# A change to a kernel

A Trainium2 kernel in raw Bass. Each change is traced through the code before it is run; then its result is given, and at the end why.

## The inputs

From the reference program:

~~~python
D_MODEL = 1024
BATCH = 1
SEQ = 512
DEPTH = 1
HG_HEADS = 4
HG_KDIM = 128
HG_VDIM = 128
HG_WIDTH = HG_HEADS * HG_KDIM
HG_CHUNK = 64
ATT_GROUPS = ((128, 1), (512, 4), (2048, 16))
ATT_HEADS_PER_GROUP = 4
ATT_HEAD_DIM = 128
N_ATT_HEADS = ATT_HEADS_PER_GROUP * len(ATT_GROUPS)
ATT_QKV_WIDTH = N_ATT_HEADS * ATT_HEAD_DIM
ATT_WIDTH = ATT_HEADS_PER_GROUP * ATT_HEAD_DIM
ATT_BLOCK = 128
ALIBI_MAX = 8.0
COL_WIDTHS = (HG_WIDTH, HG_WIDTH, HG_HEADS * HG_VDIM, HG_HEADS * HG_VDIM,
              ATT_QKV_WIDTH, ATT_QKV_WIDTH, ATT_QKV_WIDTH, D_MODEL, D_MODEL)
IN_COLS = sum(COL_WIDTHS)
D_FF = 2816
CONV_W = 3
N_MOD = 6
EPS = 1e-6
kernel_name = "hybrid_hgrn2_dilated_attn_convffn_adaln"
_drawn_inputs = setup_inputs
def setup_inputs(seed: int = 0) -> dict:
    key = jax.random.key(seed)
    ks = jax.random.split(key, 18)
    nrm = jax.random.normal
    f32 = jnp.float32
    D = D_MODEL
    return {
        "x": nrm(ks[0], (BATCH, SEQ, D), f32),
        "c": nrm(ks[1], (BATCH, D), f32),
        "w_ada": nrm(ks[2], (DEPTH, D, N_MOD * D), f32) * (0.5 * D ** -0.5),
        "b_ada": nrm(ks[3], (DEPTH, N_MOD * D), f32) * 0.01,
        "g_norm_mix": 1.0 + 0.02 * nrm(ks[4], (DEPTH, D), f32),
        "w_in": nrm(ks[5], (DEPTH, D, IN_COLS), f32) * D ** -0.5,
        "lb_logits": 0.1 * nrm(ks[6], (DEPTH + 1, HG_WIDTH), f32),
        "g_hg_norm": 1.0 + 0.02 * nrm(ks[7], (DEPTH, HG_HEADS, HG_VDIM), f32),
        "w_branch_a": nrm(ks[8], (DEPTH, HG_HEADS * HG_VDIM, D), f32) * (HG_HEADS * HG_VDIM) ** -0.5,
        "w_branch_b": nrm(ks[9], (DEPTH, ATT_WIDTH, D), f32) * ATT_WIDTH ** -0.5,
        "w_out": nrm(ks[10], (DEPTH, D, D), f32) * D ** -0.5,
        "g_norm_ffn": 1.0 + 0.02 * nrm(ks[11], (DEPTH, D), f32),
        "w_up": nrm(ks[12], (DEPTH, D, 2 * D_FF), f32) * D ** -0.5,
        "conv_w": nrm(ks[13], (DEPTH, CONV_W, D_FF), f32) * CONV_W ** -0.5,
        "conv_b": 0.01 * nrm(ks[14], (DEPTH, D_FF), f32),
        "w_down": nrm(ks[15], (DEPTH, D_FF, D), f32) * D_FF ** -0.5,
        "g_final": 1.0 + 0.02 * nrm(ks[16], (D,), f32),
    }
def setup_inputs(seed=0):
    import zlib
    import numpy as np
    out = dict(_drawn_inputs(seed))
    spreads = {}
    factors = {'b_ada': 3.143,
     'g_norm_mix': 4.412,
     'lb_logits': 8.0,
     'g_hg_norm': 7.074,
     'g_norm_ffn': 13.767,
     'conv_b': 39.059,
     'g_final': 8.287}
    for name, (base, spread) in spreads.items():
        noise = np.random.default_rng([zlib.crc32(name.encode()), seed]).standard_normal(out[name].shape)
        drawn = base * np.exp(spread * noise) if base else spread * noise
        out[name] = __import__('jax').numpy.asarray(drawn.astype(out[name].dtype))
    for name, factor in factors.items():
        out[name] = (out[name] * factor).astype(out[name].dtype)
    return out
~~~

## The kernel

This version passes the check below. Parts that the changes do not touch are left out, as marked.

~~~python
from contextlib import ExitStack
import numpy as np
import concourse.bass as bass
from concourse import mybir
F32 = mybir.dt.float32
F32R = mybir.dt.float32r
I8 = mybir.dt.int8
ALU = mybir.AluOpType
ACT = mybir.ActivationFunctionType
AX_X = mybir.AxisListType.X
P = 128
D = 1024
S = 512
KT = D // P
TT = S // P
HEADS = 4
# ... lines 17 to 19 left out
HW = HEADS * 128
GROUPS = ((128, 1), (512, 4), (2048, 16))
NG = len(GROUPS)
# ... lines 23 to 29 left out
PAIRS = 2 * NG
U_HQ, U_HF, U_HI = 0, 2, 4
U_PAIR = 6
U_HG = U_PAIR + 3 * PAIRS
U_GA = U_HG + 2
U_GB = U_GA + 4
U_A = U_GB + 4
U_B = U_A + 2
# ... lines 38 to 41 left out
C_HG, C_AQ = 3 * HW, 4 * HW
C_AK, C_AV = C_AQ + NG * HW, C_AQ + 2 * NG * HW
C_GATES = C_AQ + 3 * NG * HW
LEVELS = 7
SLOT_DIAG = 4
SLOT_LEVEL = 6
SLOT_HVT = 6
# ... lines 49 to 55 stand in the diff
MOD_UNITS = {}
# ... lines 57 to 62 stand in the diff
def score_banks(p):
    return 2 if p // 2 == 0 else 1
def plan_banks():
    uses, table, turn = [0] * 8, {}, {"gemm": 0, "small": 0, "rows": 0, "start": 0, "mod1": 0, "fourth": 0, "turn": 0, "out": 0}
    def use(name, pool):
        banks = {"gemm": (0, 1, 2), "small": (3, 4, 5, 6, 7), "rows": (2,), "start": (3, 4),
# ... lines 69 to 82 left out
    for u in range(U_UP):
# ... lines 84 to 89 left out
        for name in small_products(u):
            use(name, "small")
# ... lines 92 to 101 left out
def tiles_of(u):
# ... lines 103 to 105 left out
    if U_A <= u < U_OUT:
        return 4
    return 2 if u < U_OUT else 0
def small_products(u):
# ... lines 110 to 120 left out
    if u == SLOT_SS:
        names += [("ss", h) for h in range(HEADS)]
    for p in range(PAIRS):
# ... lines 124 to 127 left out
            if pair(p)[2] > 1:
                names += [("V", p, i) for i in range(2)]
            names += [("T", p, hh, j) for hh in range(2) for j in range(score_banks(p))]
# ... lines 131 to 143 stand in the diff
BANKS = plan_banks()
BLOCKS0 = [(0, 0), (1, 0), (1, 1), (2, 1), (2, 2), (3, 2), (3, 3)]
# ... lines 146 to 152 left out
def layer_kernel(nc, x, c, w_ada, b_ada, g_norm_mix, w_in, lb_logits, g_hg_norm, w_branch_a, w_branch_b, w_out,
                 g_norm_ffn, w_up, conv_w, conv_b, w_down, g_final, out):
    with ExitStack() as ctx:
        BASE = 16512
        def at(name, kb, shape, dt=F32):
            return nc.alloc_sbuf_tensor_at(name, shape, dt, offset=BASE + int(kb * KB))
# ... lines 159 to 161 left out
        raw.append(at("w_raw_2", 48, [P, 2048]))
        whi.append(at("w_hi_2", 64, [P, 2048], F32R))
        wlo.append(at("w_lo_2", 72, [P, 2048], F32R))
        h_hi = at("h_hi", 168, [P, KT, S], F32R)
        h_lo = at("h_lo", 184, [P, KT, S], F32R)
        x_in = at("x_in", 0, [P, TT, D])
        xn_in = at("xn_in", 16, [P, TT, D])
# ... lines 169 to 174 left out
        hv = at("hv", 24, [P, TT, HW])
        hv_features = at("hv_features", 104, [P, HEADS, S])
        hk_turned = at("hk_turned", 96, [P, HEADS, 2, P])
# ... lines 178 to 188 stand in the diff
        ya_lo = at("ya_lo", 48, [P, HEADS, S], F32R)
        qa = at("qa", 64, [P, 2, S])
# ... lines 191 to 194 left out
        probT = at("probT", 83, [P, 2, 7 * P])
        og = at("og", 90, [P, NG, HEADS, S])
# ... lines 197 to 202 stand in the diff
        sga = at("sga", 0, [P, KT, S])
        sgb = at("sgb", 16, [P, KT, S])
        m_hi = at("m_hi", 90, [P, KT, S], F32R)
        m_lo = at("m_lo", 32, [P, KT, S], F32R)
        x1 = at("x1", 48, [P, TT, D])
        g1_row = at("g1_row", 72, [P, D])
        g2_row = at("g2_row", 112, [P, D])
        gf_row = at("gf_row", 108, [P, D])
        xn_ffn = at("xn_ffn", 0, [P, TT, D])
# ... lines 212 to 216 left out
        xg = at("xg", 168, [P, TT, D])
        squares = at("squares", 184, [P, TT, D])
# ... lines 219 to 224 left out
        def small(name, cols, rows=P, dt=F32):
            nonlocal off
            t = at(name, off, [rows, cols], dt)
            off += -(-cols * 4 // 32) * 32 / KB
# ... lines 229 to 234 stand in the diff
        dint = at("dint", 119, [P, P], mybir.dt.int32)
        c_rows = small("c_rows", P, KT)
        vec_rows = small("vec_rows", P, N_VEC)
        conv_rows = small("conv_rows", P, 88)
        vec = small("vec", N_VEC)
        convc = small("convc", 88)
        mod = small("mod", 48)
        csig = small("csig", 8)
        csilu = small("csilu", 8)
        lbd = small("lbd", 4)
        lb = small("lb", 4)
        oml = small("oml", 4)
# ... lines 247 to 252 stand in the diff
        rstd = small("rstd", 12)
        nmax = small("nmax", 48)
        ssum = small("ssum", 48)
        mx = small("mx", 8)
        eglast = small("eglast", HEADS * NCHUNK)
        epsc = small("epsc", 1)
        mhalf = small("mhalf", 4)
# ... lines 260 to 262 left out
        def sem(name):
            return ctx.enter_context(nc.semaphore(name))
# ... lines 265 to 301 left out
        ssq_done = sem("ssq_done")
        sig_done = sem("sig_done")
# ... lines 304 to 309 stand in the diff
        wg_out, wg_in = sem("wg_out"), [sem("wg_in_even"), sem("wg_in_odd")]
        mdiff_done, wexp_done, crow_done = sem("mdiff_done"), sem("wexp_done"), sem("crow_done")
# ... lines 312 to 317 stand in the diff
        mean_last = sem("mean_last")
        y_last = {(t, half): sem(f"y_tile{t}_half{half}") for t, half in OUT_HALVES}
        x2_done, y_done, out_done = sem("x2_done"), sem("y_done"), sem("out_done")
        def claim(eng, name):
            b, n = BANKS[name]
            if n:
                eng.wait_ge(free[b], n)
            return bank[b]
        def filled(ins, name):
            ins.then_inc(full[BANKS[name][0]], 1)
        def ready(eng, name):
            b, n = BANKS[name]
            eng.wait_ge(full[b], n + 1)
            return bank[b]
        def release(ins, name):
            ins.then_inc(free[BANKS[name][0]], 1)
        def evacuated(eng, name):
            b, n = BANKS[name]
            eng.wait_ge(free[b], n + 1)
# ... lines 337 to 354 left out
        def unit_source(u):
# ... lines 356 to 362 left out
            if u < U_A:
                return cols_of(w_in, C_GATES + 256 * (u - U_GA))
            if u < U_OUT:
                w, j = (w_branch_a, u - U_A) if u < U_B else (w_branch_b, u - U_B)
# ... lines 367 to 373 left out
        def _(sp):
            def rows(dst, r0, src, n):
                sp.dma_start(dst[r0:r0 + n, :], src).then_inc(vec_in, 16)
            def load_unit(u, src, slot):
                sp.wait_ge(hi_done, u - 1)
# ... lines 379 to 384 stand in the diff
            for t in range(TT):
                sp.dma_start(x_in[:, t, :], x_tok[:, t, :]).then_inc(x_in_s[t], 16)
            def ada_half(j, half):
                ks = slice(4 * half, 4 * half + 4)
                for i in range(2):
                    sp.dma_start(ada[j][:, ks, 256 * i:256 * i + 256],
                                 cols_of(w_ada, D * i + 256 * j)[:, ks, :]).then_inc(ada_in[j][half], 16)
            def first_shares(j):
                for u in range(2):
                    sp.dma_start(raw[u][:, 512 * j:512 * j + 512].rearrange("p (k c) -> p k c", c=256),
# ... lines 395 to 412 left out
            ready(sp, ("mod1", 1))
            sp.dma_start(raw[2][:, :].rearrange("p (k c) -> p k c", c=256), unit_source(2)).then_inc(raw_in[0], 16)
# ... lines 415 to 424 stand in the diff
                    sp.dma_start(wg_dram, m_row[:, :, :]).then_inc(wg_out, 16)
                    sp.wait_ge(wg_out, 16)
                    group_rows(0)
                    ready(sp, ("mod2", max(MOD_UNITS)))
                    group_rows(1)
                if SLOT_BC + 3 < u <= SLOT_BC + 5:
                    h = u - SLOT_BC - 2
                    sp.wait_ge(ybfull_done, h - 1)
                    group_rows(h)
                if u - 1 == MOD_SLOT:
                    ready(sp, ("o", HEADS - 1))
                for n in MOD_UNITS.get(u - 1, ()):
                    if n >= MOD_FIRST + 2:
                        sp.wait_ge(part_done, n - MOD_FIRST - 1)
                    sp.dma_start(ada2[n % 2][:, :, :], cols_of(w_ada, 256 * n)).then_inc(ada2_in[n % 2], 16)
            with sp.Fori(0, FT // 2) as i:
# ... lines 441 to 444 left out
            with sp.Fori(0, FT // 4) as i:
# ... lines 446 to 448 left out
            sp.wait_ge(y_done, 1)
            sp.dma_start(out_tok[:, 0, :], x1[:, 0, :]).then_inc(out_done, 16)
            for t, half in OUT_HALVES:
                cols = slice(512 * half, 512 * half + 512)
                sp.wait_ge(y_last[t, half], 1)
                sp.dma_start(out_tok[:, t, cols], x1[:, t, cols]).then_inc(out_done, 16)
            sp.wait_ge(out_done, 16 * (1 + len(OUT_HALVES)))
        @block.gpsimd
        def _(pool):
# ... lines 458 to 495 left out
            def low_h(k):
                pool.wait_ge(h_hi_done, k + 1)
                pool.tensor_tensor(h_lo[:, k, :], h_part(k), h_hi[:, k, :].bitcast(F32),
                                   ALU.subtract).then_inc(h_lo_done[k], 1)
            def low_h2(half, k):
                pool.wait_ge(h2_hi_done, half * KT + k + 1)
                pool.tensor_tensor(h_lo[:, k, HALF[half]], h2_part(half, k), h_hi[:, k, HALF[half]].bitcast(F32),
                                   ALU.subtract).then_inc(h2_lo_done[half][1], 1)
# ... lines 504 to 516 left out
            def low_share(j, u):
# ... lines 518 to 522 left out
                pool.tensor_tensor(wlo[u][:, cols], raw[u][:, cols], whi[u][:, cols].bitcast(F32),
                                   ALU.subtract).then_inc(lo_share if j < KT // 2 - 1 else lo_done, 1)
# ... lines 525 to 556 left out
            def final_weight(t, cols):
                pool.wait_ge(x2_done, 2 * t + (2 if cols.stop == D else 1))
# ... lines 559 to 574 left out
        def _(act):
            def high_part(slot, landed):
                act.wait_ge(raw_in[slot], landed - 16)
                act.activation(whi[slot][:, :], raw[slot][:, :], ACT.Copy).then_inc(hi_done, 1)
# ... lines 579 to 594 left out
            def first_h(j):
                act.wait_ge(mod1_done, j + 1)
                for k in (2 * j, 2 * j + 1):
# ... lines 598 to 600 left out
                    release(act.activation(h_part(k), b[:, :], ACT.Identity, scale=a1[:, k:k + 1],
                                           bias=mod[:, k:k + 1]), ("xT", 0, k))
                    evacuated(act, ("xT", 0, k))
                    act.activation(h_hi[:, k, :], h_part(k), ACT.Copy).then_inc(h_hi_done, 1)
            def high_share(j, u):
                cols = slice(512 * j, 512 * j + 512)
                act.activation(whi[u][:, cols], raw[u][:, cols],
                               ACT.Copy).then_inc(hi_share if j < KT // 2 - 1 else hi_done, 1)
            act.wait_ge(consts, 1)
            evacuated(act, "cT")
# ... lines 611 to 614 left out
            for t in range(TT - 1):
                act.activation(xn_in[:, t, :], x_in[:, t, :], ACT.Copy, scale=rstd[:, t:t + 1]).then_inc(xn_done[0], 1)
# ... lines 617 to 624 left out
            def small_results(u):
                if u in (SLOT_HVT + 1, SLOT_HVT + 2):
                    for t in range(2 * (u - SLOT_HVT) - 2, 2 * (u - SLOT_HVT)):
                        b = ready(act, ("hvT", t))
                        release(act.activation(hv[:, t, :], b[:, :], ACT.Copy), ("hvT", t))
                if u == SLOT_DIAG:
                    act.wait_ge(f_done, HEADS)
                    act.activation(hp[:, :, :], hp[:, :, :], ACT.Ln).then_inc(logf_done, 1)
                if SLOT_LEVEL <= u < SLOT_LEVEL + LEVELS:
                    level_exp(u - SLOT_LEVEL)
# ... lines 635 to 643 stand in the diff
                        src, dst = (a.rearrange("p (pr two tok) -> p pr two tok", two=2, tok=P)
# ... lines 645 to 650 stand in the diff
                        release(act.activation(o_rs[:, h, :], b[:, :], ACT.Ln, scale=1.0 / 128, bias=epsc[:, :]), ("ss", h))
                    for h in range(HEADS):
                        evacuated(act, ("ss", h))
                        act.activation(o_rs[:, h, :], o_rs[:, h, :], ACT.Exp, scale=-0.5).then_inc(rs_done, 1)
                for p in range(PAIRS):
# ... lines 656 to 658 left out
                    if u == s + 2:
                        if p:
                            ready(act, ("O", p - 1, 1))
# ... lines 662 to 664 left out
                if u == SLOT_KDT:
# ... lines 666 to 676 left out
                    act.activation(m_row[:, :, :], m_row[:, :, :], ACT.Exp).then_inc(wexp_done, 1)
                if SLOT_BC < u <= SLOT_BC + HEADS:
# ... lines 679 to 692 stand in the diff
                dv = dec[:, :, :].rearrange("p h (blk pos tok) -> p (h blk) pos tok", pos=2, tok=half)
                act.wait_ge(d1_done, j + 1)
# ... lines 695 to 708 left out
            def copy_probT(p, hh):
                for j in range(score_banks(p)):
                    b = ready(act, ("T", p, hh, j))
                    n = sum(block_bank(p, i)[0] == j for i in range(len(blocks_of(p)))) * P
                    release(act.activation(probT[:, hh, 3 * P * j:3 * P * j + n], b[:, 0:n], ACT.Copy), ("T", p, hh, j))
            def scatter_o(p, hh):
                g, h0, d = pair(p)
                b = ready(act, ("O", p, hh))
                release(act.activation(og[:, g, h0 + hh, :].rearrange("p (l res) -> p res l", res=d),
                                    b[:, :].rearrange("p (res l) -> p res l", res=d), ACT.Copy), ("O", p, hh))
            def gather_row(dst, name, g):
                d = ORDER[g]
                b = ready(act, (name, g))
                release(act.activation(dst[:, g, :].rearrange("p (l res) -> p res l", res=d),
                                    b[0:HEADS, :].rearrange("p (res l) -> p res l", res=d), ACT.Copy), (name, g))
            def evacuate(u):
# ... lines 725 to 745 left out
                elif U_HG <= u < U_GA:
# ... lines 747 to 752 left out
                    for t in range(2):
                        h = 2 * (u - U_HG) + t
                        act.wait_ge(yfull_done, h + 1)
                        act.activation(ya_hi[:, h, :], yh[:, h, :], ACT.Copy).then_inc(yahi_done, 1)
# ... lines 757 to 763 left out
                elif U_B <= u < U_OUT:
                    if u == U_B:
                        act.wait_ge(yblo_done, HEADS)
                    for t in range(4):
                        f = 4 * (u - U_B) + t
                        act.wait_ge(mfull_done, f + 1)
                        act.activation(m_hi[:, f, :], sgb[:, f, :], ACT.Copy).then_inc(mhi_done, 1)
# ... lines 771 to 794 left out
            def high_pair(half, j):
                k = 2 * j
                act.wait_ge(h2_tmp_done, half * KT // 2 + j + 1)
                act.activation(h_hi[:, k, HALF[half]], h2_part(half, k), ACT.Copy).then_inc(h2_hi_done, 1)
# ... lines 799 to 805 left out
                act.activation(h_hi[:, k, HALF[half]], h2_part(half, k), ACT.Copy).then_inc(h2_hi_done, 1)
# ... lines 807 to 815 left out
            with act.Fori(0, FT // 2) as i:
# ... lines 817 to 827 left out
                for t in range(2):
                    bk, n = BANKS[f"val{t}"]
                    act.wait_ge(free[bk], i + (n + 1))
                    act.activation(act_hi[:, bass.ds(2 * i + t, 1), :].rearrange("p a s -> p (a s)"), gelu[:, t, :],
                                   ACT.Copy).then_inc(ahi_done, 1)
# ... lines 833 to 860 left out
        def _(pe):
            def mm(o, lhsT, rhs, start=True, stop=True, **kw):
                return pe.matmul(o, lhsT, rhs, start=start, stop=stop, **kw)
            def transpose(o, i):
                return pe.transpose(o, i, ident[0:i.shape[0], 0:i.shape[0]])
# ... lines 866 to 921 left out
            def first_two_tiles(u, width):
# ... lines 923 to 930 left out
                if u == U_B:
                    pe.wait_ge(yblo_done, HEADS)
# ... lines 933 to 998 left out
            def small(u):
# ... lines 1000 to 1007 left out
                if u == SLOT_DIAG:
# ... lines 1009 to 1011 left out
                    for h in range(HEADS):
                        b = claim(pe, ("diag", h))
                        for t in range(TT):
# ... lines 1015 to 1017 left out
                            else:
                                ins = mm(b[:, tok], hk[:, h, tok], hq[:, h, tok])
                        filled(ins, ("diag", h))
                if SLOT_LEVEL <= u < SLOT_LEVEL + LEVELS:
# ... lines 1022 to 1024 left out
                    for i in range(2):
                        b = claim(pe, ("lev", j, i))
                        for n in range(4):
                            h, t = 2 * i + n // 2, 2 * (n % 2)
                            ins = mm(b[:, n * P:(n + 1) * P], z[:, h, t * P:(t + 1) * P], z[:, h, (t + 1) * P:(t + 2) * P])
                        filled(ins, ("lev", j, i))
                if u == SLOT_UPD:
                    for t in range(TT):
                        evacuated(pe, ("hvT", t))
                    for c in range(NCHUNK - 1):
                        evacuated(pe, ("kdT", c))
                        b = claim(pe, ("upd", c))
                        for h in range(HEADS):
                            ins = mm(b[:, h * P:(h + 1) * P], kd[:, c, h * P:(h + 1) * P], hv[:, c, h * P:(h + 1) * P])
                        filled(ins, ("upd", c))
                if u == SLOT_O:
                    for c in range(NCHUNK - 1):
                        evacuated(pe, ("upd", c))
                    for i in range(2):
                        evacuated(pe, ("lev", LEVELS - 1, i))
                    for h in range(HEADS):
                        b = claim(pe, ("o", h))
                        for t in range(TT):
                            tok = slice(t * P, (t + 1) * P)
                            mm(b[:, tok], hv[:, t, h * P:(h + 1) * P], scT[:, h, tok], start=t == 0, stop=False,
                               skip_group_check=True)
                        for c in range(1, NCHUNK):
                            tok = slice(c * P, (c + 1) * P)
                            ins = mm(b[:, tok], st[:, c - 1, h * P:(h + 1) * P], zz[0][:, h, tok], start=False,
                                     stop=c == NCHUNK - 1, skip_group_check=True)
# ... lines 1055 to 1063 stand in the diff
                        for t in range(2):
                            evacuated(pe, ("g", s - 2, t))
                            evacuated(pe, ("g", s - 1, t))
                        scores(p)
                    if u == s + 1 and pair(p)[2] > 1:
                        for t in range(2):
                            evacuated(pe, ("g", s, t))
                        for i in range(2):
                            b = claim(pe, ("V", p, i))
# ... lines 1073 to 1075 left out
                            filled(ins, ("V", p, i))
                    if u == s + 1:
                        for hh in range(2):
                            pe.wait_ge(prob_done, 2 * p + hh + 1)
                            bb = [claim(pe, ("T", p, hh, j)) for j in range(score_banks(p))]
                            n_blocks = len(blocks_of(p))
                            for n in range(n_blocks):
                                j, col = block_bank(p, n)
                                ins = transpose(bb[j][:, col:col + P], prob[:, hh, n * P:(n + 1) * P])
                                if n == n_blocks - 1 or block_bank(p, n + 1)[0] != j:
                                    filled(ins, ("T", p, hh, j))
                    if u == s + 2:
                        if pair(p)[2] > 1:
                            for i in range(2):
                                evacuated(pe, ("V", p, i))
                        else:
                            for t in range(4):
                                evacuated(pe, ("g", s, t))
                        for hh in range(2):
                            b = claim(pe, ("O", p, hh))
                            for j in range(score_banks(p)):
                                evacuated(pe, ("T", p, hh, j))
                            blocks = blocks_of(p)
                            for n, (q, k) in enumerate(blocks):
                                first = n == 0 or blocks[n - 1][0] != q
                                last = n == len(blocks) - 1 or blocks[n + 1][0] != q
                                ins = mm(b[:, q * P:(q + 1) * P], va[:, k, hh * P:(hh + 1) * P],
                                         probT[:, hh, n * P:(n + 1) * P], first, last)
# ... lines 1104 to 1110 stand in the diff
                        filled(ins, ("kdT", t))
                if u in (SLOT_STAT, SLOT_STAT + 1):
                    name, src = (("mT", nmax), ("sT", ssum))[u - SLOT_STAT]
                    for g in range(NG):
                        b = claim(pe, (name, g))
                        for q in range(TT):
# ... lines 1117 to 1131 stand in the diff
                        ins = modulation(b, 2 * i, n, part2[n % 4])
                    filled(ins, ("mod2", u - 1))
            def growing_products(j, u):
# ... lines 1135 to 1139 left out
                if j == 0:
                    for t in range(2):
                        claim(pe, ("g", u, t))
                def both_tiles(k, w, a, stop):
                    for t in range(2):
                        o = bank[BANKS["g", u, t][0]]
                        ins = mm(o[:, :], w[:, k, t * P:(t + 1) * P], a[:, k, :], k == 0 and w is parts[0] and a is h_hi, stop,
                                 skip_group_check=True)
                        if stop:
                            filled(ins, ("g", u, t))
# ... lines 1150 to 1232 left out
        def _(dve):
# ... lines 1234 to 1286 left out
            def low_h(k):
                dve.wait_ge(h_hi_done, k + 1)
                tt(h_lo[:, k, :], h_part(k), h_hi[:, k, :].bitcast(F32), ALU.subtract).then_inc(h_lo_done[k], 1)
            def low_h2(half, k):
                dve.wait_ge(h2_hi_done, half * KT + k + 1)
                tt(h_lo[:, k, HALF[half]], h2_part(half, k), h_hi[:, k, HALF[half]].bitcast(F32),
                   ALU.subtract).then_inc(h2_lo_done[half][0], 1)
# ... lines 1294 to 1297 left out
            for j in range(KT // 2):
                pair_sums(j)
                if j == 0:
# ... lines 1301 to 1303 left out
                    tt(lbd[:, :], vec[:, LB:LB + 4], vec[:, LB + 4:LB + 8], ALU.subtract).then_inc(lbd_done, 1)
# ... lines 1305 to 1318 left out
            def small_results(u):
# ... lines 1320 to 1326 left out
                if u - 2 in MOD_UNITS:
                    units = MOD_UNITS[u - 2]
# ... lines 1329 to 1332 left out
                    release(dve.tensor_reduce(mod[:, cols], turned_sums, AX_X, ALU.add), ("mod2", u - 2))
                    evacuated(dve, ("mod2", u - 2))
                    tt(mod[:, cols], mod[:, cols], vec[:, cols], ALU.add).then_inc(mod2_done, 1)
                if u == max(MOD_UNITS) + 2:
                    dve.wait_ge(mod2_done, len(MOD_UNITS))
                    stt(a2[:, :], mod[:, 32:40], 1.0, vec[:, G_FFN:G_FFN + 8], ALU.add, ALU.mult)
                    link(ts(gp[:, 0:8], mod[:, 16:24], 1.0, None, ALU.add))
                    ts(gp[:, 8:16], mod[:, 40:48], 1.0, None, ALU.add).then_inc(gp_done, 1)
                if u == SLOT_DIAG + 1:
                    for h in range(HEADS):
                        b = ready(dve, ("diag", h))
                        release(dve.copy_predicated(scT[:, h, :], diag[:, :], b[:, :]), ("diag", h))
# ... lines 1345 to 1348 left out
                if u == SLOT_KDT:
# ... lines 1350 to 1352 left out
                    tt(dc, pc[:, :, CHUNK - 1:CHUNK].broadcast_to([P, HEADS * NCHUNK, CHUNK]), pc, ALU.subtract).then_inc(kdif_done, 1)
                if u == SLOT_KDT + 1:
                    dve.wait_ge(kdec_done, 1)
                    for t in range(TT - 1):
                        b = ready(dve, ("kdT", t))
# ... lines 1358 to 1367 stand in the diff
                        softmax_max(p, 0)
                    if u == s + 2:
                        if p:
                            ready(dve, ("O", p - 1, 1))
                        if pair(p)[2] > 1:
                            for i in range(2):
                                b = ready(dve, ("V", p, i))
                                release(dve.tensor_copy(va[:, 2 * i:2 * i + 2, :],
                                                     b[:, :].rearrange("p (res e) -> p res e", res=2)), ("V", p, i))
                        for j in range(score_banks(p)):
                            b = ready(dve, ("T", p, 0, j))
                            n = sum(block_bank(p, i)[0] == j for i in range(len(blocks_of(p)))) * P
                            release(dve.tensor_copy(probT[:, 0, 3 * P * j:3 * P * j + n], b[:, 0:n]), ("T", p, 0, j))
                    if u == s + 3:
                        g, h0, d = pair(p)
                        b = ready(dve, ("O", p, 0))
                        release(dve.tensor_copy(og[:, g, h0, :].rearrange("p (l res) -> p res l", res=d),
                                             b[:, :].rearrange("p (res l) -> p res l", res=d)), ("O", p, 0))
                if SLOT_LEVEL <= u < SLOT_LEVEL + LEVELS:
                    level_products(u - SLOT_LEVEL)
                if u == SLOT_KDT:
# ... lines 1389 to 1392 left out
                for p in range(PAIRS):
# ... lines 1394 to 1401 left out
            def level_scores(j):
                half = 1 << j
                dve.wait_ge(masks_done, j + 1)
                for i in range(2):
                    b = ready(dve, ("lev", j, i))
                    src = b[:, :].rearrange("p (n blk pos tok) -> p n blk pos tok", n=4, pos=2, tok=half)
# ... lines 1408 to 1420 left out
            def level_sums(j):
# ... lines 1422 to 1426 left out
                tt(v["d"][:, :, 0, :], total, v["p"][:, :, 0, :], ALU.subtract).then_inc(d1_done, 1)
# ... lines 1428 to 1505 left out
            def merge_groups(h):
# ... lines 1507 to 1513 left out
                tt(yb_lo[:, h, :], og[:, 0, h, :], yb_hi[:, h, :].bitcast(F32), ALU.subtract).then_inc(yblo_done, 1)
# ... lines 1515 to 1521 left out
            def evacuate(u):
# ... lines 1523 to 1536 left out
                elif u < U_PAIR:
                    for t in range(2):
                        h = 2 * (u - U_HI) + t
                        b = ready(dve, ("g", u, t))
                        src, dst = (a.rearrange("p (pr two tok) -> p pr two tok", two=2, tok=P)
# ... lines 1542 to 1559 left out
                elif u < U_GA:
                    for t in range(2):
# ... lines 1562 to 1564 left out
                        release(tt(sgt[:, h % 2, :], b[:, :], sgt[:, h % 2, :], ALU.mult), ("g", u, t))
                        evacuated(dve, ("g", u, t))
                        tt(yh[:, h, :], yh[:, h, :], sgt[:, h % 2, :], ALU.mult).then_inc(yfull_done, 1)
                    for t in range(2):
                        h = 2 * (u - U_HG) + t
                        dve.wait_ge(yahi_done, h + 1)
                        tt(ya_lo[:, h, :], yh[:, h, :], ya_hi[:, h, :].bitcast(F32), ALU.subtract).then_inc(yalo_done, 1)
                elif U_A <= u < U_B:
                    for t in range(4):
                        f = 4 * (u - U_A) + t
                        if t == 0 and u == U_A:
                            for v in range(U_GA, U_A):
                                for i in range(2):
                                    evacuated(dve, ("g", v, i))
                        b = ready(dve, ("g", u, t))
                        release(tt(sga[:, f, :], sga[:, f, :], b[:, :], ALU.mult), ("g", u, t))
                elif U_B <= u < U_OUT:
                    for t in range(4):
                        f = 4 * (u - U_B) + t
                        b = ready(dve, ("g", u, t))
                        release(tt(sgb[:, f, :], sgb[:, f, :], b[:, :], ALU.mult), ("g", u, t))
                        evacuated(dve, ("g", u, t))
                        tt(sgb[:, f, :], sgb[:, f, :], sga[:, f, :], ALU.add).then_inc(mfull_done, 1)
                        if f:
                            merged_low(f - 1)
                    if u == U_OUT - 1:
                        merged_low(KT - 1)
# ... lines 1592 to 1599 stand in the diff
                        for t in range(TT):
                            residual(0, t)
            def residual(c, t):
                gated(c, t)
                added(c, t)
            def gated(c, t):
                b = ready(dve, ("out", c, t))
                link(tt(b[:, :], b[:, :], g1_row[:, 512 * c:512 * c + 512], ALU.mult))
            def added(c, t):
                b, cols = bank[BANKS["out", c, t][0]], slice(512 * c, 512 * c + 512)
                release(tt(x1[:, t, cols], x1[:, t, cols], b[:, :], ALU.add), ("out", c, t))
            def merged_low(f):
                dve.wait_ge(mhi_done, f + 1)
                tt(m_lo[:, f, :], sgb[:, f, :], m_hi[:, f, :].bitcast(F32), ALU.subtract).then_inc(mlo_done, 1)
            def mean_square(t):
                dve.wait_ge(ssp_done, TT + t + 1)
                stt(ssq[:, TT + t:TT + t + 1], ssp[:, 4 * t + 1:4 * t + 2], 1.0 / D, mean0[:, t:t + 1], ALU.mult,
# ... lines 1617 to 1620 left out
            def last_tiles():
                dve.wait_ge(ssp_done, TT)
                link(ts(mean0[:, :], ssp[:, :].rearrange("p (t v) -> p t v", v=4)[:, :, 0], 1.0 / D, EPS, ALU.mult, ALU.add))
# ... lines 1624 to 1627 left out
                xn_again(1, slice(0, D))
# ... lines 1629 to 1646 left out
            for u in range(U_UP):
                small_results(u)
                for n in MOD_UNITS.get(u, ()):
                    dve.wait_ge(ada2_in[n % 2], 16 * ((n - MOD_FIRST) // 2 + 1))
                    if n >= MOD_FIRST + 4:
                        ready(dve, ("mod2", max(v for v in MOD_UNITS if MOD_UNITS[v][0] <= n - 4)))
                    partial_sums(ada2[n % 2], part2[n % 4][:, :])
                evacuate(u)
                if u == SLOT_KDT:
# ... lines 1656 to 1664 left out
            with dve.Fori(0, FT // 2) as i:
# ... lines 1666 to 1680 left out
                for t in range(2):
                    dve.wait_ge(ahi_done, 2 * i + t + 1)
                    hi = act_hi[:, bass.ds(2 * i + t, 1), :].rearrange("p a s -> p (a s)")
# ... lines 1684 to 1691 stand in the diff
            def first_mean(t):
                col = 2 * TT + t
                dve.wait_ge(sq_done, TT + 2 * t + 1)
                link(ts(ssq[:, col:col + 1], ssp[:, 2 * t:2 * t + 1], 1.0 / D, EPS, ALU.mult, ALU.add))
            def full_mean(t):
                col = 2 * TT + t
                dve.wait_ge(sq_done, TT + 2 * t + 2)
                stt(ssq[:, col:col + 1], ssp[:, 2 * t + 1:2 * t + 2], 1.0 / D, ssq[:, col:col + 1], ALU.mult,
# ... lines 1700 to 1705 left out
            for t in range(TT):
                for half in range(2):
                    cols = slice(512 * half, 512 * half + 512)
                    b = ready(dve, ("y", t, half))
                    link(tt(b[:, :], b[:, :], g2_row[:, cols], ALU.mult))
# ... lines 1711 to 1722 left out
def kernel(**inputs):
# ... lines 1724 to 1727 left out
    for name in _INS:
        a = np.ascontiguousarray(inputs[name])
        arrays[f"in_{name}_dram"] = a
        args.append(nc.dram_tensor(f"in_{name}_dram", a.shape, mybir.dt.from_np(a.dtype), kind="ExternalInput").ap())
    shape, dtype = _OUT
    args.append(nc.dram_tensor("out_dram", shape, mybir.dt.from_np(np.dtype(dtype)), kind="ExternalOutput").ap())
# ... lines 1734 to 1736 left out
~~~

## The check

Each version is built for the chip and then run in the instruction-level simulator with its race detector on. The run must end, and the outputs must be finite and agree with the reference within bounds. A version can fail by a data race, a semaphore race, a deadlock, NaN or inf, wrong values, a read of memory that it has not written, or a refusal by the build. The simulator fills memory that was never written with NaN and refuses most reads of bytes that still belong to an earlier tile.

## Change 1, to the kernel above

~~~diff
--- before.py
+++ after.py
@@ -49,7 +49,6 @@
 SLOT_KDT, SLOT_UPD, SLOT_O, SLOT_SS = 13, 14, 15, 16
 SLOT_STAT = U_PAIR + 3 * PAIRS + 2
 SLOT_BC = SLOT_STAT + 3
-SLOT_ROW = U_A
 MOD_FIRST = 8
 OUT_HALVES = ((1, 0), (2, 1), (1, 1), (2, 0), (3, 0), (3, 1))
 MOD_SLOT, MOD_TWICE = 17, (19, 20, 22, 23, 26)
@@ -57,6 +56,7 @@
 for _u in range(MOD_SLOT, MOD_SLOT + 11):
     _n = MOD_FIRST + sum(len(v) for v in MOD_UNITS.values())
     MOD_UNITS[_u] = tuple(range(_n, _n + (2 if _u in MOD_TWICE else 1)))
+SLOT_GATES = max(MOD_UNITS) + 3
 def pair(p):
     g = p // 2
     return g, 2 * (p % 2), ORDER[g]
@@ -131,13 +131,13 @@
         if u == s + 2:
             names += [("O", p, hh) for hh in range(2)]
     if u == SLOT_KDT:
-        names += [("kdT", t) for t in range(TT)]
+        names += [("kdT", t) for t in range(TT - 1)]
     if u == SLOT_STAT:
         names += [("mT", g) for g in range(NG)]
     if u == SLOT_STAT + 1:
         names += [("sT", g) for g in range(NG)]
-    if u in (SLOT_ROW, SLOT_ROW + 1):
-        names += [("row", u - SLOT_ROW, i) for i in range(2)]
+    if u == SLOT_GATES:
+        names.append("gates")
     if u - 1 in MOD_UNITS:
         names.append(("mod2", u - 1))
     return names
@@ -178,11 +178,13 @@
         dec = at("dec", 32, [P, HEADS, S])
         zz = [at("z0", 40, [P, HEADS, S]), at("z1", 48, [P, HEADS, S])]
         scT = at("scT", 56, [P, HEADS, S])
-        kd = at("kd", 8, [P, TT, HW])
+        kd = at("kd", 8, [P, TT - 1, HW])
         st = at("st", 16, [P, NCHUNK - 1, HW])
         o_sb = at("o_sb", 8, [P, HEADS, S])
         o_sq = at("o_sq", 48, [P, HEADS, S])
         o_rs = at("o_rs", 0, [P, HEADS, S])
+        sq_hi = at("sq_hi", 56, [P, HEADS, S], F32R)
+        sq_lo = at("sq_lo", 40, [P, HEADS, S], F32R)
         yh = at("yh", 32, [P, HEADS, S])
         sgt = at("sgt", 56, [P, 2, S])
         ya_hi = at("ya_hi", 40, [P, HEADS, S], F32R)
@@ -197,6 +199,7 @@
         m_row = at("m_row", 32, [HEADS, NG, S])
         s_row = at("s_row", 56, [HEADS, NG, S])
         wg = [at("wg_even", 114, [P, NG, S]), at("wg_odd", 84, [P, NG, S])]
+        gates_dram = nc.dram_tensor("gates", (2 * KT, P), F32, kind="Internal").ap()
         wg_dram = nc.dram_tensor("group_weights", (HEADS, NG, S), F32, kind="Internal").ap()
         yb_hi = at("yb_hi", 64, [P, HEADS, S], F32R)
         yb_lo = at("yb_lo", 76, [P, HEADS, S], F32R)
@@ -229,6 +232,7 @@
             return t
         ident = small("ident", P)
         ones = small("ones", P)
+        ones_r = small("ones_r", P, dt=F32R)
         dist0 = small("dist0", 2 * P)
         dist1 = small("dist1", P)
         dist2 = small("dist2", P)
@@ -247,6 +251,7 @@
         a1 = small("a1", 8)
         a2 = small("a2", 8)
         gp = small("gp", 16)
+        gates = small("gates", P, 2 * KT)
         ssq = small("ssq", 12)
         ssp = small("ssp", 16)
         mean0 = small("mean0", 4)
@@ -304,6 +309,7 @@
         f_done, logf_done = sem("f_done"), sem("logf_done")
         d1_done, e_done, z_done, p_done = sem("d1_done"), sem("e_done"), sem("z_done"), sem("p_done")
         eg_done, kdif_done, ke_done, kdec_done = sem("eg_done"), sem("kdif_done"), sem("ke_done"), sem("kdec_done")
+        sqhi_done, sqlo_done = sem("sqhi_done"), sem("sqlo_done")
         osq_done, rs_done, yfull_done, yahi_done, yalo_done = (
             sem("osq_done"), sem("rs_done"), sem("yfull_done"), sem("yahi_done"), sem("yalo_done"))
         nmax_done, prob_done = sem("nmax_done"), sem("prob_done")
@@ -312,6 +318,8 @@
         ybfull_done, ybhi_done, yblo_done = sem("ybfull_done"), sem("ybhi_done"), sem("yblo_done")
         mfull_done, mhi_done, mlo_done = sem("mfull_done"), sem("mhi_done"), sem("mlo_done")
         gp_done = sem("gp_done")
+        gates_done, gates_out = sem("gates_done"), sem("gates_out")
+        gate_in = [sem(f"gate_in{w}") for w in range(2)]
         conv0_done, tap_done, gelu_done, ahi_done, alo_done = (
             sem("conv0_done"), sem("tap_done"), sem("gelu_done"), sem("ahi_done"), sem("alo_done"))
         xg_done = sem("xg_done")
@@ -379,6 +387,9 @@
                 sp.wait_ge(lo_done, u - 1)
                 width = src.shape[2]
                 sp.dma_start(raw[slot][:, :].rearrange("p (k c) -> p k c", c=width), src).then_inc(raw_in[slot], 16)
+            def gate_row(w):
+                src = gates_dram[KT * w:KT * (w + 1), :].rearrange("(a k) p -> a (k p)", a=1)
+                sp.dma_start((g1_row, g2_row)[w][:, :], src.broadcast_to([P, D])).then_inc(gate_in[w], 16)
             def group_rows(h):
                 sp.dma_start(wg[h % 2][:, :, :], wg_dram[h:h + 1].broadcast_to([P, NG, S])).then_inc(wg_in[h % 2], 16)
             sp.dma_start(c_rows[:, :], c.rearrange("b (k p) -> (b k) p", p=P)).then_inc(c_in, 16)
@@ -415,10 +426,17 @@
             for u in range(U_UP):
                 if u >= 3:
                     load_unit(u, unit_source(u), u % 2)
+                if u == SLOT_GATES + 4:
+                    sp.wait_ge(gates_done, 1)
+                    sp.dma_start(gates_dram, gates[:, :]).then_inc(gates_out, 16)
+                    sp.wait_ge(gates_out, 16)
+                    ready(sp, ("O", PAIRS - 1, 1))
+                    gate_row(0)
                 if u == U_B + 2:
                     ready(sp, ("g", U_B - 1, 3))
                     sp.wait_ge(yblo_done, HEADS)
                     sp.dma_start(x1[:, :, :], x_tok).then_inc(x_again, 16)
+                    gate_row(1)
                     sp.dma_start(gf_row[:, :], g_final.rearrange("(a d) -> a d", a=1).broadcast_to([P, D])).then_inc(gf_in, 16)
                 if u == SLOT_BC + 3:
                     sp.wait_ge(crow_done, 1)
@@ -635,9 +653,6 @@
                 if u == SLOT_KDT:
                     act.wait_ge(kdif_done, 1)
                     act.activation(dec[:, :, :], dec[:, :, :], ACT.Exp).then_inc(ke_done, 1)
-                if u == SLOT_KDT + 1:
-                    b = ready(act, ("kdT", TT - 1))
-                    release(act.activation(kd[:, TT - 1, :], b[:, :], ACT.Copy), ("kdT", TT - 1))
                 if u == SLOT_O + 1:
                     for h in range(HEADS):
                         b = ready(act, ("o", h))
@@ -645,6 +660,9 @@
                                     for a in (b[:, :], o_sb[:, h, :]))
                         act.activation(dst[:, :, 0, :], src[:, :, 0, :], ACT.Copy)
                         release(act.activation(dst[:, :, 1, :], src[:, :, 1, ::-1], ACT.Copy), ("o", h))
+                    for h in range(HEADS):
+                        act.wait_ge(osq_done, h + 1)
+                        act.activation(sq_hi[:, h, :], o_sq[:, h, :], ACT.Copy).then_inc(sqhi_done, 1)
                 if u == SLOT_SS + 1:
                     for h in range(HEADS):
                         b = ready(act, ("ss", h))
@@ -679,14 +697,11 @@
                     h = u - SLOT_BC - 1
                     act.wait_ge(ybfull_done, h + 1)
                     act.activation(yb_hi[:, h, :], og[:, 0, h, :], ACT.Copy).then_inc(ybhi_done, 1)
-                if u in (SLOT_ROW + 1, SLOT_ROW + 2):
-                    w = u - SLOT_ROW - 1
-                    if w == 1:
-                        act.wait_ge(yblo_done, HEADS)
-                    for i in range(2):
-                        b = ready(act, ("row", w, i))
-                        row = (g1_row, g2_row)[w]
-                        release(act.activation(row[:, 512 * i:512 * i + 512], b[:, :], ACT.Copy), ("row", w, i))
+                if u == SLOT_GATES + 1:
+                    b = ready(act, "gates")
+                    act.activation(gates[:, :], b[0:2 * KT, 0:P], ACT.Copy).then_inc(gates_done, 1)
+                    act.wait_ge(gates_done, 1)
+                    release(act.activation(gates[:, 0:1], gates[:, 0:1], ACT.Copy), "gates")
             def level_exp(j):
                 half = 1 << j
                 pv = hp[:, :, :].rearrange("p h (blk pos tok) -> p (h blk) pos tok", pos=2, tok=half)
@@ -1055,9 +1070,11 @@
                         filled(ins, ("o", h))
                 if u == SLOT_SS:
                     for h in range(HEADS):
-                        pe.wait_ge(osq_done, h + 1)
                         b = claim(pe, ("ss", h))
-                        filled(mm(b[:, :], ones[:, :], o_sq[:, h, :]), ("ss", h))
+                        pe.wait_ge(sqhi_done, h + 1)
+                        mm(b[:, :], ones_r[:, :], sq_hi[:, h, :], True, False)
+                        pe.wait_ge(sqlo_done, h + 1)
+                        filled(mm(b[:, :], ones_r[:, :], sq_lo[:, h, :], False, True), ("ss", h))
                 for p in range(PAIRS):
                     s = U_PAIR + 3 * p + 2
                     if u == s:
@@ -1104,7 +1121,7 @@
                             filled(ins, ("O", p, hh))
                 if u == SLOT_KDT:
                     pe.wait_ge(kdec_done, 1)
-                    for t in range(TT):
+                    for t in range(TT - 1):
                         b = claim(pe, ("kdT", t))
                         for h in range(HEADS):
                             ins = transpose(b[:, h * P:(h + 1) * P], zz[1][:, h, t * P:(t + 1) * P])
@@ -1117,15 +1134,10 @@
                             col = (g * TT + q) * HEADS
                             ins = transpose(b[0:HEADS, q * P:(q + 1) * P], src[:, col:col + HEADS])
                         filled(ins, (name, g))
-                if u in (SLOT_ROW, SLOT_ROW + 1):
-                    w = u - SLOT_ROW
+                if u == SLOT_GATES:
                     pe.wait_ge(gp_done, 1)
-                    for i in range(2):
-                        b = claim(pe, ("row", w, i))
-                        for k in range(4):
-                            n = 8 * w + 4 * i + k
-                            ins = transpose(b[:, k * P:(k + 1) * P], gp[:, n:n + 1].broadcast_to([P, P]))
-                        filled(ins, ("row", w, i))
+                    b = claim(pe, "gates")
+                    filled(transpose(b[0:2 * KT, 0:P], gp[:, :]), "gates")
                 if u - 1 in MOD_UNITS:
                     b = claim(pe, ("mod2", u - 1))
                     for i, n in enumerate(MOD_UNITS[u - 1]):
@@ -1358,10 +1370,14 @@
                         release(dve.tensor_copy(kd[:, t, :], b[:, :]), ("kdT", t))
                 if u == SLOT_UPD + 1:
                     states()
+                    dve.tensor_copy(ones_r[:, :], ones[:, :])
                 if u == SLOT_O + 1:
                     for h in range(HEADS):
                         evacuated(dve, ("o", h))
                         tt(o_sq[:, h, :], o_sb[:, h, :], o_sb[:, h, :], ALU.mult).then_inc(osq_done, 1)
+                    for h in range(HEADS):
+                        dve.wait_ge(sqhi_done, h + 1)
+                        tt(sq_lo[:, h, :], o_sq[:, h, :], sq_hi[:, h, :].bitcast(F32), ALU.subtract).then_inc(sqlo_done, 1)
                 for p in range(PAIRS):
                     s = U_PAIR + 3 * p + 2
                     if u == s + 1:
@@ -1592,8 +1608,7 @@
                 elif u >= U_OUT and (u - U_OUT) % 2:
                     if u == U_OUT + 1:
                         dve.wait_ge(x_again, 16)
-                        for i in range(2):
-                            evacuated(dve, ("row", 0, i))
+                        dve.wait_ge(gate_in[0], 16)
                     if u == U_UP - 1:
                         last_tiles()
                     else:
@@ -1684,8 +1699,7 @@
                     lo = act_lo[:, bass.ds(2 * i + t, 1), :].rearrange("p a s -> p (a s)")
                     tt(lo, gelu[:, t, :], hi.bitcast(F32), ALU.subtract).then_inc(alo_done, 1)
             dve.wait_ge(gf_in, 16)
-            for i in range(2):
-                evacuated(dve, ("row", 1, i))
+            dve.wait_ge(gate_in[1], 16)
             def mean(t):
                 first_mean(t)
                 full_mean(t)
~~~

### Trace

1. Hunks in diff order:
   - `SLOT_ROW` goes. `SLOT_GATES = max(MOD_UNITS) + 3` arrives.
   - kdT products drop from four to three; the row products become one `"gates"` product in the small pool, banks 3 to 7.
   - `kd` shrinks to three tiles. `sq_hi` is placed at 56 KB and `sq_lo` at 40 KB, 8 KB each.
   - A DRAM tensor `gates` (16, 128) and small tensors `ones_r` and `gates` are added, 512 bytes a partition each.
   - New semaphores: sqhi, sqlo, gates_done, gates_out, gate_in[0..1].
   - SP gains the store of `gates` and two broadcast row loads into `g1_row` and `g2_row`.
   - ACT loses the kdT 3 and row copies, gains `sq_hi`, and gains the gates copy with a second one-column copy.
   - PE uses two F32R matmuls per ss, three kdT, and one gates transpose.
   - DVE writes `ones_r` and `sq_lo`, and waits on `gate_in` in place of row evacuations.

2. Slots. PAIRS = 6, so U_HG = 24, U_GA = 26, U_GB = 30, U_A = 34, U_B = 36, U_OUT = 38. MOD_UNITS keys run 17 to 27, so SLOT_GATES = 30. mod2 products are made at u = 18 to 28 and reduced at u = 19 to 29. `gp_done` rises in DVE `small_results(29)`. PE waits for it at 30, ACT copies at 31, SP stores at 34.

3. Is the fourth kdT needed? PE reads `kd[:, c, ...]` for c in range(NCHUNK - 1) = 0, 1, 2 and waits `evacuated(pe, ("kdT", c))` for the same three. DVE evacuates `range(TT - 1)`, the same three. Producer, evacuator and plan agree at 3, and `small_products` supplies the bank counts for all engines.

4. `sq_hi` at 56..64 lies over `scT`, which PE reads in the o products. ACT first passes `ready(act, ("o", h))` for h = 0..3, so those matmuls have completed. `sq_lo` at 40..48 lies over `z0`, also a PE operand there. DVE has passed `evacuated(dve, ("o", h))` for all four heads, which follow the same fills. Closed for both. The later tenants `sgt` and `ya_hi` come at u = 24, after ACT's `ready(act, ("ss", h))` at 17.

5. Can the ss exchange lock? At u = 16, ACT copies o 0..3 and then waits `osq_done` 1..4. DVE makes the four `o_sq`, then waits `sqhi_done` 1..4. Neither waits for PE's ss here. For h = 0 PE waits sqhi 1, then sqlo 1; for h = 3 it waits 4 and 4. A claim of ss may need V or T banks, which DVE frees later in the same `small_results`, after `sq_lo` and independently of PE's ss. No cycle.

6. Operands of ss. `ones_r` is F32R, written by DVE from `ones` at u = 15, before the `osq_done` increments at 16. PE's first ss matmul waits on `sqhi_done`, which ACT raises after `osq_done`. The Trainium skill gives the Vector queue as strict FIFO, and the increment comes from a later Vector instruction. `sq_hi` and `sq_lo` are F32R and written before their waits; `start` True then False on one bank forms one accumulation group. The high and low parts sum to the square, so the values hold.

7. Gates transpose: `gp` [128, 16] goes to `b[0:16, 0:128]`, and row n holds gate column n. `gate_row(w)` takes rows 8w..8w+7 flattened to 1024, so element n*128 + p matches the old rows. SP waits `gates_out` 16 before reading DRAM back. The DRAM order is closed.

8. `g1_row` at 72..76: `yb_hi` ends at 72 and `yb_lo` starts at 76. The tenants of lines 191 to 194 are left out. SP waits `ready(sp, ("O", PAIRS - 1, 1))`, which ends PE's attention reads. `g2_row` at 112..116 overlaps `og` (90..114) and `wg_even` (114..120); its load follows `sp.wait_ge(yblo_done, HEADS)`, after the merges. DVE's `gate_in` waits of 16 cover one DMA each.

9. Does SP at u = 34 lock? It waits `gates_done`, set at ACT u = 31. ACT at 31 first waits `ybfull_done` 2, fed by `group_rows(1)` at SP u = 32, already issued. `group_rows(3)` comes after the gates block and is wanted by ACT only at 33. No cycle.

10. The gates copy itself. ACT writes all of `gates` from PSUM and increments `gates_done` to 1. It then waits for that value and issues `release(act.activation(gates[:, 0:1], gates[:, 0:1], ACT.Copy), "gates")`. That is a second write, to column 0 of the same buffer, after the signal. SP waits `gates_done` ≥ 1 only, then runs `sp.dma_start(gates_dram, gates[:, :])`, which reads column 0. Is the second write ordered before this read?
   - The second copy increments only `free` of the gates bank, and SP's store does not wait for that.
   - `ready(sp, ("O", PAIRS - 1, 1))` stands after the store and concerns a PE product of u = 25.
   - `load_unit(34)` just before waits `hi_done` ≥ 33, hence ACT's high part of unit 32. The ACT loop that places it (within lines 807 to 815) is left out. If that part is issued before `small_results(31)`, it orders nothing; if after, it would order the copy.
   - At u = 33, `ybfull_done` 1 concerns head 0's merge and does not pass through this ACT copy.

   On the printed lines, the wait meant to protect the store is met by the first copy while a write to the same bytes is still to come. The values are identical, but an unordered write and DMA read is still a data race.

11. Other places. SBUF growth is 1 KiB; the base of the small region and lines 260 to 262 are left out, so no total can be formed. The DRAM tensor and the SBUF tensor are both named "gates"; the Trainium skill does not say whether the build minds. The gates bank is released exactly once, so later counts agree.

12. Weighing. The squares path, kdT count, row layout and waits hold. The fault found is the write of `gates[:, 0:1]` after `gates_done`, against SP's DMA read. Only the unseen place of the high part of unit 32 could order it. The forecast is a data race, with a pass next if that hidden order exists, and the shared name a smaller risk of refusal.

Verdict before the run: it fails with a data race (chance of passing: 42 in 100).

### Result

The version failed with a data race.

~~~text
RaceCondition: Single-core race (core 0)
READ(gates_148) without proper synchronization with prior op WRITE(gates_148) which is Activation instruction #216, but this READ is only synchronized with Activation instructions through #215. The current op is SDMA packets on HWDGE queue of SP (qSPDynamicHW) engines 0,1,2,3,4,5,6,7,8,9,10,11,12,13,14,15 (#89 on engine 0).
Prior Instruction I-1148 : ACT Activation wait:S[gates_done]>=1 out=[dt.float32@gates_148_set:[[128, 16], [1, 1]]] in=[dt.float32@gates_148_set:[[128, 16], [1, 1]], 0, 1, 0] func=ActivationFunctionType.Copy  update:S[bank_free3]++1
Current Instruction I-337 :  SP DMACopy wait:S[gates_done]>=1 out=[dt.float32@gates_set:[[128, 16], [1, 128]]] in=[dt.float32@gates_148_set:[[128, 16], [1, 128]]] queue=qSPDynamicHW mode=Copy oob_is_err=True cce_op=AluOpType.bypass single_packet=False ant_dge_precooked=True  update:S[gates_out]+=16
~~~

## Trying a fix

Step 10 found this fault. Activation #215 is the full copy that raises `gates_done`; #216, I-1148, rewrites column 0 and raises only `bank_free3`, which the store I-337 never awaits. One repair is one write whose completion both frees the bank and admits the store.

~~~diff
--- before.py
+++ after.py
@@ -319,5 +319,5 @@
         mfull_done, mhi_done, mlo_done = sem("mfull_done"), sem("mhi_done"), sem("mlo_done")
         gp_done = sem("gp_done")
-        gates_done, gates_out = sem("gates_done"), sem("gates_out")
+        gates_out = sem("gates_out")
         gate_in = [sem(f"gate_in{w}") for w in range(2)]
         conv0_done, tap_done, gelu_done, ahi_done, alo_done = (
@@ -428,5 +428,5 @@
                     load_unit(u, unit_source(u), u % 2)
                 if u == SLOT_GATES + 4:
-                    sp.wait_ge(gates_done, 1)
+                    evacuated(sp, "gates")
                     sp.dma_start(gates_dram, gates[:, :]).then_inc(gates_out, 16)
                     sp.wait_ge(gates_out, 16)
@@ -700,7 +700,5 @@
                 if u == SLOT_GATES + 1:
                     b = ready(act, "gates")
-                    act.activation(gates[:, :], b[0:2 * KT, 0:P], ACT.Copy).then_inc(gates_done, 1)
-                    act.wait_ge(gates_done, 1)
-                    release(act.activation(gates[:, 0:1], gates[:, 0:1], ACT.Copy), "gates")
+                    release(act.activation(gates[:, :], b[0:2 * KT, 0:P], ACT.Copy), "gates")
             def level_exp(j):
                 half = 1 << j
~~~

The only write of `gates` now carries the bank release, and the store waits for that count. Later releases of this bank follow claims that wait for it, so extra increments are harmless, and the gates product still releases once. The new wait needs only ACT's work at u = 31, as before. The remaining risk is a fault that the first one hid after u = 34: the DRAM read-back, or hidden tenants under `g1_row` and `g2_row`. A pass is likely. Chance of passing: 87 in 100.

The patched version passed the check.

The pass confirms that one copy carrying the bank's release, awaited by SP, orders the store; the store, the read-back and the row loads also ran clean. It is a cure: the second write is gone, and SP's wait counts the release that the only write carries, in place of `gates_done`. It gives up no part of the change, only a redundant copy. The patched version was not run on a chip. The printed code shows no other place to mend.

## Why change 1 failed

The rule, as the message states it, is that a read must be synchronized with every earlier write of its bytes; a wait orders only what stands before the increment that it counts. Before the change each row copy carried its own `release`, and DVE waited `evacuated(dve, ("row", 0, i))`, which counted the last write.

On a chip the order is missing too, but by the code #216 puts column 0's own values back, after waiting for the first copy; either order stores the same gates. So only the checker objects as far as values go; chip behaviour is not run.

The trace in hindsight. Step 10 decided it: right buffer, both copies, SP's wait and the uncounted release.

One loosely worded clause, in step 5: "V or T banks, which DVE frees". DVE's printed code releases V and `("T", p, 0, j)` only; the other T release printed is ACT's `copy_probT`, whose calls are left out. The conclusion of no lock is not touched, and the pass bears it out.

Step 10 left open whether unit 32's high part orders the copy, since its place is within left-out lines; the message's "through #215" settles that it does not. Step 11's doubt about two tensors named "gates" is settled: the message shows `gates_148` and `gates_set` built side by side. Step 6 took the `ones_r` order from queue order; the message is silent, and the patched version keeps those lines and passes.

To carry over. When a change adds a second write to a buffer after the increment that announces it, check that the read is ordered after the last write, through the reader's own wait or another one, even if that write only puts the same values back.
